# A change to a kernel

A Trainium2 kernel in Tile. Each change is traced through the code before it is run; then its result is given, and at the end why.

## The inputs

From the reference program:

~~~python
D_MODEL = 2048
BATCH = 1
SEQ = 256
DEPTH = 1
CHUNK = 64
EPS = 1e-6
NEG_INF = -1e30
GMLP_BLOCK = 128
GMLP_GROUPS = 8
GMLP_WIDTH = 1024
GMLP_GROUP_DIM = GMLP_WIDTH // GMLP_GROUPS
ATT_HEADS = 16
ATT_HEAD_DIM = 64
ATT_WIDTH = ATT_HEADS * ATT_HEAD_DIM
LEFT_CHUNKS = 8
BAND = LEFT_CHUNKS + 1
MAX_REL = 256
N_BRANCH = 2
IN_COLS = 2 * GMLP_WIDTH + 3 * ATT_WIDTH + N_BRANCH * D_MODEL
N_GROUPS = 4
EXPERTS_PER_GROUP = 8
TOP_K = 2
D_EXPERT = 512
N_MOD = 6
kernel_name = 'hybrid_gmlp_bandattn_hmoe_adaln'
_drawn_inputs = setup_inputs
def setup_inputs(seed: int = 0) -> dict:
    key = jax.random.key(seed)
    ks = jax.random.split(key, 24)
    f32 = jnp.float32
    L, D = DEPTH, D_MODEL
    def nrm(k, shape, scale):
        return jax.random.normal(k, shape, f32) * scale
    return {
        'x': nrm(ks[0], (BATCH, SEQ, D), 1.0),
        'c': nrm(ks[1], (BATCH, D), 1.0),
        'ada_w': nrm(ks[2], (L, D, N_MOD * D), 0.5 * D ** -0.5),
        'ada_b': nrm(ks[3], (L, N_MOD * D), 0.02),
        'norm1_g': 1.0 + nrm(ks[4], (L, D), 0.1),
        'w_in': nrm(ks[5], (L, D, IN_COLS), D ** -0.5),
        'gmlp_ln_g': 1.0 + nrm(ks[6], (L, GMLP_WIDTH), 0.1),
        'gmlp_ln_b': nrm(ks[7], (L, GMLP_WIDTH), 0.02),
        'gmlp_w_s': nrm(ks[8], (L, GMLP_GROUPS, GMLP_BLOCK, GMLP_BLOCK), GMLP_BLOCK ** -0.5),
        'gmlp_b_s': 1.0 + nrm(ks[9], (L, GMLP_GROUPS, GMLP_BLOCK), 0.1),
        'rel_bias': nrm(ks[10], (L, ATT_HEADS, 2 * MAX_REL + 1), 0.5),
        'w_branch_a': nrm(ks[11], (L, GMLP_WIDTH, D), GMLP_WIDTH ** -0.5),
        'w_branch_b': nrm(ks[12], (L, ATT_WIDTH, D), ATT_WIDTH ** -0.5),
        'w_out': nrm(ks[13], (L, D, D), D ** -0.5),
        'norm2_g': 1.0 + nrm(ks[14], (L, D), 0.1),
        'w_group': nrm(ks[15], (L, D, N_GROUPS), D ** -0.5),
        'w_expert': nrm(ks[16], (L, N_GROUPS, D, EXPERTS_PER_GROUP), D ** -0.5),
        'w1': nrm(ks[17], (L, N_GROUPS, EXPERTS_PER_GROUP, D, D_EXPERT), D ** -0.5),
        'w3': nrm(ks[18], (L, N_GROUPS, EXPERTS_PER_GROUP, D, D_EXPERT), D ** -0.5),
        'w2': nrm(ks[19], (L, N_GROUPS, EXPERTS_PER_GROUP, D_EXPERT, D), D_EXPERT ** -0.5),
        'final_g': 1.0 + nrm(ks[20], (D,), 0.1),
    }
def setup_inputs(seed=0):
    import zlib
    import numpy as np
    out = dict(_drawn_inputs(seed))
    spreads = {}
    factors = {'ada_b': 2.756,
     'gmlp_ln_g': 4.019,
     'gmlp_ln_b': 30.306,
     'gmlp_b_s': 4.245,
     'rel_bias': 3.328}
    for name, (base, spread) in spreads.items():
        noise = np.random.default_rng([zlib.crc32(name.encode()), seed]).standard_normal(out[name].shape)
        drawn = base * np.exp(spread * noise) if base else spread * noise
        out[name] = jnp.asarray(drawn.astype(out[name].dtype))
    for name, factor in factors.items():
        out[name] = (out[name] * factor).astype(out[name].dtype)
    return out
~~~

## The kernel

This version passes the check below. Parts that the changes do not touch are left out, as marked.

~~~python
import itertools
from contextlib import ExitStack
import concourse.bass as bass
import concourse.tile as tile
from concourse import mybir
from concourse.bass import ds
from concourse.masks import make_identity
from concourse._compat import with_exitstack
F32 = mybir.dt.float32
F32R = mybir.dt.float32r
I32 = mybir.dt.int32
AF = mybir.ActivationFunctionType
ALU = mybir.AluOpType
AX = mybir.AxisListType
P = 128
S = 256
NT = 2
D = 2048
ND = D // P
CH = 64
EPS = 1e-6
NEG = -1e30
GW = 1024
AW = 1024
H = 16
DH = 64
REL = 513
NG = 4
NE = 8
E = NG * NE
FE = 512
CAP = 64
PAIRS = 2 * S
CW = 1024
Q = 4
JQ = D // (Q * P)
BLOCKS = (4, 4, 4, 4)
PACE = (0.75, 1.0, 1.0, 0.8, 0.7, 0.7, 0.7)
OUT_CUTS = ((0, 1024), (1024, 512), (1536, 512))
@with_exitstack
def hybrid_block(
    ctx: ExitStack,
    tc: tile.TileContext,
    x: bass.AP,
    c: bass.AP,
    ada_w: bass.AP,
    ada_b: bass.AP,
    norm1_g: bass.AP,
    w_in: bass.AP,
    gmlp_ln_g: bass.AP,
    gmlp_ln_b: bass.AP,
    gmlp_w_s: bass.AP,
    gmlp_b_s: bass.AP,
    rel_bias: bass.AP,
    w_branch_a: bass.AP,
    w_branch_b: bass.AP,
    w_out: bass.AP,
    norm2_g: bass.AP,
    w_group: bass.AP,
    w_expert: bass.AP,
    w1: bass.AP,
    w3: bass.AP,
    w2: bass.AP,
    final_g: bass.AP,
    out: bass.AP,
):
    nc = tc.nc
    sb = ctx.enter_context(tc.tile_pool(name="sb", bufs=1))
    ps = ctx.enter_context(tc.tile_pool(name="ps", bufs=1, space=bass.MemoryType.PSUM))
    dr = ctx.enter_context(tc.tile_pool(name="dr", bufs=1, space=bass.MemoryType.DRAM))
    uid = [0]
    def T(shape, tag, dt=F32):
        uid[0] += 1
        return sb.tile(list(shape), dt, tag=tag, name=f"{tag}_{uid[0]}")
    class Ring:
        def __init__(self, tags):
            self.tags = list(tags)
            self.i = 0
        def next(self):
            self.i = (self.i + 1) % len(self.tags)
            return self.tags[self.i - 1]
        def sb(self, shape, dt=F32):
            return T(shape, self.next(), dt)
        def ps(self, shape=(P, 512)):
            uid[0] += 1
            t = self.next()
            return ps.tile(list(shape), F32, tag=t, name=f"{t}_{uid[0]}")
    raws = Ring(["r0", "r1", "r2", "r3"])
    split = T([P, 4, CW], "W", F32R)
    nsplit = [0]
    bk = Ring([f"b{i}" for i in range(7)])
    sk = Ring(["b7"])
    def load(shape, src):
        t = raws.sb(shape)
        nc.sync.dma_start(out=t, in_=src)
        return t
    pending = []
    def push(prepare, products):
        prepare()
        if pending:
            pending.pop()()
        pending.append(products)
    def drain():
        if pending:
            pending.pop()()
    sides = []
    def tick():
        for g in list(sides):
            if next(g, "end") == "end":
                sides.remove(g)
    def flush():
        drain()
        while sides:
            tick()
    ident = T([P, P], "ident")
    make_identity(nc, ident)
    ones = T([P, P], "ones")
    nc.vector.memset(ones, 1.0)
    mhalf = T([P, 2], "mhalf")
    nc.vector.memset(mhalf, -0.5)
# ... lines 121 to 130 left out
    ):
        nc.scalar.dma_start(out=rows[r0 : r0 + src.shape[0], :], in_=src)
        r0 += src.shape[0]
    for t in range(NT):
        nc.scalar.dma_start(out=xt[t], in_=x[0, t * P : (t + 1) * P, :])
    ws = [T([P, 4, P], "a0"), T([P, 4, P], "a1")]
    for i in range(2):
        nc.gpsimd.dma_start(out=ws[i], in_=gmlp_w_s[0, 4 * i : 4 * i + 4].rearrange("g t s -> t g s"))
    cps = bk.ps()
    nc.tensor.transpose(cps[:, 0:P], rows, ident)
    cols = T([P, P], "cols")
    nc.vector.tensor_copy(cols, cps[:, 0:P])
    sc = T([P, ND], "sc")
    nc.scalar.activation(sc, cols[:, 0:ND], AF.Silu)
    g1c = cols[:, 16:32]
    b_shift = cols[:, 32:48]
# ... lines 147 to 152 left out
    hl = T([P, ND, S], "dD", F32R)
    accs = Ring(["f0", "f4"])
    def ada_block(k0, n):
        w = n * P
        acc = accs.sb([P, 2, w])
        nj = 16 // n
        for j0 in range(0, ND, nj):
            rw = raws.sb([P, nj, 2, w])
            for m in range(2):
                nc.sync.dma_start(
                    out=rw[:, :, m, :],
                    in_=ada_w[
# ... lines 165 to 168 left out
            for jj in range(nj):
                j = j0 + jj
                if j == 0:
                    nc.vector.tensor_scalar(acc, rw[:, jj], sc[:, 0:1], None, op0=ALU.mult)
                else:
                    nc.vector.scalar_tensor_tensor(
                        out=acc, in0=rw[:, jj], scalar=sc[:, j : j + 1], in1=acc,
                        op0=ALU.mult, op1=ALU.add,
                    )
                yield
        ks = slice(k0, k0 + n)
        sums = T([P, 2, n], "sums")
        for m in range(2):
            tp = sk.ps()
            for i in range(n):
                nc.tensor.transpose(
                    tp[:, i * P : (i + 1) * P], acc[:, m, i * P : (i + 1) * P], ident
                )
            nc.vector.tensor_reduce(
                out=sums[:, m, :], in_=tp[:, 0:w].rearrange("p (a b) -> p a b", a=n), axis=AX.X, op=ALU.add
            )
        nc.vector.tensor_add(sh1[:, ks], sums[:, 0, :], b_shift[:, ks])
        nc.vector.tensor_add(sg1[:, ks], sums[:, 1, :], b_scale[:, ks])
        nc.vector.scalar_tensor_tensor(
            out=sg1[:, ks], in0=sg1[:, ks], scalar=1.0, in1=g1c[:, ks], op0=ALU.add, op1=ALU.mult
        )
        yield
        for j in range(k0, k0 + n):
            nc.scalar.activation(
                hx[:, j, :], hx[:, j, :], AF.Identity, bias=sh1[:, j : j + 1], scale=sg1[:, j : j + 1]
            )
            nc.scalar.copy(hh[:, j, :], hx[:, j, :])
            nc.vector.tensor_sub(hl[:, j, :], hx[:, j, :], hh[:, j, :].bitcast(F32))
            if j % 2 == 1:
                yield
    def inv_rms(ss, name):
        ve = T([P, NT], f"ve_{name}")
        nc.vector.tensor_scalar(ve, ss, 1.0 / D, EPS, op0=ALU.mult, op1=ALU.add)
        rs = T([P, NT], f"rs_{name}")
        nc.gpsimd.tensor_tensor(out=rs, in0=ve, in1=mhalf, op=ALU.pow)
        return rs
    first = ada_block(0, BLOCKS[0])
    ss1 = T([P, NT], "ss1")
    scr = T([P, D], "e2")
    for t in range(NT):
        nc.scalar.activation(scr, xt[t], AF.Square, accum_out=ss1[:, t : t + 1])
    rs1 = inv_rms(ss1, "n1")
    for t in range(NT):
        nc.scalar.activation(xt[t], xt[t], AF.Copy, scale=rs1[:, t : t + 1])
    for j in range(0, ND, 2):
        tp = bk.ps()
# ... lines 220 to 229 left out
        tp = bk.ps()
# ... lines 231 to 234 left out
    for _ in first:
        pass
    def run_steps(lh, ll, w, k0, n, c0, evac, with_ada=None, cw=CW, after=None):
        nhf = cw // 512
        npc = 4096 // cw
# ... lines 240 to 272 left out
                def prepare(wh=wh, wl=wl, src=rw[:, jj, :]):
                    nc.scalar.copy(wh, src)
                    nc.vector.tensor_sub(wl, src, wh.bitcast(F32))
                    if with_ada is not None:
                        next(with_ada, None)
                push(prepare, prods(k, wh, wl, k == k0 + n - 1))
    def lh_h(k):
        return hh[:, k, :]
    def ll_h(k):
        return hl[:, k, :]
# ... lines 283 to 294 left out
    )
    def home_evac(dst, func, begin, last):
        def f(t, hf, p):
            o = dst[:, t, hf * 512 : (hf + 1) * 512]
            if begin:
                nc.scalar.copy(o, p)
            else:
                nc.vector.tensor_add(o, o, p)
            if last and func is not None and hf == 1:
                nc.scalar.activation(dst[:, t, :], dst[:, t, :], func)
        return f
    def load_bias(dst, half):
        src = rel_bias[0, 8 * half : 8 * half + 8, :]
        nc.gpsimd.dma_start(
            out=dst,
            in_=bass.AP(tensor=src.tensor, offset=src.offset + 129, ap=[[1, P], [REL, 8], [1, S]]),
        )
    sum2 = T([P, 2, Q, JQ], "sum2")
    mod_state = {}
# ... lines 314 to 325 left out
        def fetch(i, q):
            what, m, half, tag = units[i]
            c0 = m * D + half * CW
            return load(
                [P, 4, CW],
                ada_w[0, q * 512 : (q + 1) * 512, c0 : c0 + CW].rearrange("(j p) n -> p j n", p=P),
            )
        def biased(i):
            return units[i][0] in ("gate1", "gate2") and i < len(units) - 1
        def start(i):
            what, m, half, tag = units[i]
            acc = accs[i] = T([P, CW], tag)
            if biased(i):
                c0 = m * D + half * CW
                nc.gpsimd.memset(acc, 0.0)
                nc.gpsimd.dma_start(out=acc[0:1, :], in_=ada_b[0:1, c0 : c0 + CW])
        pieces = [(i, q) for i in range(len(units)) for q in range(4)]
        fetched = []
        def ahead(n):
            for i, q in pieces[len(fetched) : n]:
                fetched.append(fetch(i, q))
# ... lines 347 to 409 left out
    def paced(g):
        due = 0.0
        while True:
            due += pace[0]
            while due >= 1.0:
                due -= 1.0
                if next(g, "end") == "end":
                    return
            yield
# ... lines 419 to 431 left out
        for c0, dst, func in homes:
# ... lines 433 to 441 left out
    bk = Ring([f"b{i}" for i in range(5)])
    sk = Ring([f"b{i}" for i in range(5, 8)])
# ... lines 444 to 579 left out
        live = [ga, gm]
# ... lines 581 to 600 left out
    GO = 2 * GW + 3 * AW
    gates = {}
    def gate_evac(i, half):
        def f(t, hf, p):
            if half not in gates:
                if half == 0:
                    g = T([P, 2, NT, CW], "dB")
                    gates[half] = [g[:, 0], g[:, 1]]
                else:
                    gates[half] = [T([P, NT, CW], "x0"), T([P, NT, CW], "x1")]
            nc.scalar.activation(gates[half][i][:, t, hf * 512 : (hf + 1) * 512], p, AF.Sigmoid)
        return f
    for half in range(2):
# ... lines 614 to 618 left out
    def mul_evac(g):
        def f(t, hf, p):
            o = g[0][:, t, hf * 512 : (hf + 1) * 512]
            nc.vector.tensor_mul(o, o, p)
        return f
    def merge_evac(g):
        def f(t, hf, p):
            cs = slice(hf * 512, (hf + 1) * 512)
            nc.vector.tensor_mul(g[1][:, t, cs], g[1][:, t, cs], p)
            nc.vector.tensor_add(g[0][:, t, cs], g[0][:, t, cs], g[1][:, t, cs])
        return f
# ... lines 630 to 646 left out
    def branch(w, half, lh, ll, evac, after):
        run_steps(lh, ll, w[0], 0, 8, half * CW, evac, with_ada=ada, after=after)
    R = type("Router", (), {})()
# ... lines 650 to 663 left out
    def reload_x():
        R.xa = T([P, NT, D], "dB")
        nc.scalar.dma_start(out=R.xa, in_=x[0].rearrange("(t p) d -> p t d", p=P))
        sides.append(router_setup())
    def perm(v):
        return v.rearrange("(q p j) -> p q j", q=Q, j=JQ)
    def local(shape):
        n = 1
        for k in shape[1:]:
            n *= k
        v = R.late[: shape[0], R.used : R.used + n]
        R.used += n
        if len(shape) == 3:
            v = v.rearrange("p (a b) -> p a b", a=shape[1])
        elif len(shape) == 4:
            v = v.rearrange("p (a b c) -> p a b c", a=shape[1], b=shape[2])
        return v
# ... lines 681 to 683 left out
    iotaD = T([P, P], "iotaD")
    def router_setup():
        R.late = T([P, 4096], "E")
# ... lines 687 to 739 left out
    for half in range(2):
# ... lines 741 to 749 left out
    sk = Ring(["b5", "b6"])
    uid[0] += 1
    pl = ps.tile([P, 512], F32, tag="b7", name=f"pl_{uid[0]}")
    ss2 = T([P, NT, Q], "ss2")
    tmps = Ring(["f2x", "f2y"])
    def split_x1(t, q):
        xv = R.xa[:, t, q * 512 : (q + 1) * 512].rearrange("a (p j) -> a j p", j=JQ)
        if q < 2:
            if (q, t) == (0, 0) or (q, t) == (1, 0):
                xq[q] = T([P, NT, 2, JQ, P], f"x{q}", F32R)
            h, l = xq[q][:, t, 0], xq[q][:, t, 1]
        else:
            i = (q - 2) * 4 + t * 2
            h, l = T([P, JQ, P], f"a{i}", F32R), T([P, JQ, P], f"a{i + 1}", F32R)
        nc.scalar.copy(h, xv)
        nc.vector.tensor_sub(l, xv, h.bitcast(F32))
        x1p[q, t] = (h, l)
    xq = {}
    x1p = {}
    def out_evac(c0, last):
        def f(t, hf, p):
            o = c0 + hf * 512
            q = o // 512
            cs = slice(o, o + 512)
            xa = R.xa
            tmp = tmps.sb([P, 512])
            nc.vector.tensor_mul(tmp, p, mod_state["gate1"][:, cs])
            nc.vector.tensor_add(xa[:, t, cs], xa[:, t, cs], tmp)
            nc.scalar.activation(tmp, xa[:, t, cs], AF.Square, accum_out=ss2[:, t, q : q + 1])
            if not last:
                deferred.append((t, q))
        return f
    deferred = []
    def split_later():
        while deferred:
            split_x1(*deferred.pop(0))
            yield
# ... lines 787 to 789 left out
        rts, xa, wr = R.rts, R.xa, R.wr
# ... lines 791 to 812 left out
    def lh_m(k):
        return mxT[0][:, k, :]
    def ll_m(k):
        return mxT[1][:, k, :]
    def after_out(c0, cw):
        def f():
            sides.append(itertools.chain(*[route(q) for q in range(c0 // 512, (c0 + cw) // 512)]))
            sides.append(split_later())
        return f
    pace[0] = PACE[6]
    for c0, cw in OUT_CUTS:
# ... lines 824 to 830 left out
    xa, iota, lT, tri, rdn, fold, brow = R.xa, R.iota, R.lT, R.tri, R.rdn, R.fold, R.brow
# ... lines 832 to 841 left out
    for t in range(NT):
# ... lines 843 to 845 left out
        )
    def first_max(dst, vals, n, mx, onehot=True):
        nc.vector.tensor_reduce(out=mx, in_=vals, axis=AX.X, op=ALU.max)
        nc.vector.tensor_tensor(out=dst, in0=vals, in1=mx.to_broadcast([P, NT, n]), op=ALU.is_equal)
        nc.vector.tensor_mul(dst, dst, rdn[:, 0:n].unsqueeze(1).to_broadcast([P, NT, n]))
        m2 = local([P, NT, 1])
        nc.vector.tensor_reduce(out=m2, in_=dst, axis=AX.X, op=ALU.max)
        if onehot:
            nc.vector.tensor_tensor(out=dst, in0=dst, in1=m2.to_broadcast([P, NT, n]), op=ALU.is_equal)
        return m2
    rsb = T([P, 2, NT, P], "f2y", F32R)
    for t in range(NT):
        nc.scalar.activation(rsb[:, 0, t, :], ones, AF.Copy, scale=rs2[:, t : t + 1])
    gmx = local([P, NT, 1])
    goh = local([P, NT, NG])
# ... lines 861 to 864 left out
    es = local([P, NT, NE])
    nc.vector.tensor_reduce(out=es, in_=esm.rearrange("p t g e -> p t e g"), axis=AX.X, op=ALU.add)
    m1 = local([P, NT, 1])
    oh1 = local([P, NT, NE])
    ix1 = first_max(oh1, es, NE, m1)
    nc.vector.scalar_tensor_tensor(
        out=es, in0=oh1, scalar=-3.0e38, in1=es, op0=ALU.mult, op1=ALU.add
    )
    m2 = local([P, NT, 1])
    ix2 = first_max(local([P, NT, NE]), es, NE, m2, onehot=False)
    base = local([P, NT, 1])
    nc.vector.tensor_scalar(base, gix, -8.0, 144.0, op0=ALU.mult, op1=ALU.add)
    ids = []
    hit = []
    pre = local([P, NT, E])
    iob = iota[:, 0:E].unsqueeze(1).to_broadcast([P, NT, E])
    for i, ix in enumerate((ix1, ix2)):
        d = local([P, NT, 1])
        nc.vector.tensor_sub(d, base, ix)
        ids.append(d.to_broadcast([P, NT, E]))
    pre2 = local([P, NT, E])
    nc.vector.tensor_tensor(out=pre, in0=iob, in1=ids[0], op=ALU.is_gt)
    nc.vector.tensor_tensor(out=pre2, in0=iob, in1=ids[1], op=ALU.is_gt)
    nc.vector.tensor_add(pre, pre, pre2)
    for i in range(2):
        a = local([P, NT, E])
        nc.vector.tensor_tensor(out=a, in0=iob, in1=ids[i], op=ALU.is_equal)
        hit.append(a)
    asg = T([P, NT, E], "asg")
    nc.vector.tensor_add(asg, hit[0], hit[1])
    ppos = sk.ps()
    p3 = ppos[:, 0 : 3 * E].rearrange("p (a e) -> p a e", a=3)
    for t in range(NT):
        nc.tensor.matmul(
            p3, ones, pre[:, t, :].unsqueeze(1).to_broadcast([P, 3, E]), start=(t == 0), stop=False
        )
    nc.tensor.matmul(ppos[:, E : 2 * E], tri, asg[:, 0, :], start=False, stop=False)
    nc.tensor.matmul(ppos[:, 2 * E : 3 * E], ones, asg[:, 0, :], start=False, stop=False)
    nc.tensor.matmul(ppos[:, 2 * E : 3 * E], tri, asg[:, 1, :], start=False, stop=True)
    for t in range(NT):
        nc.vector.scalar_tensor_tensor(
            out=rsb[:, 1, t, :], in0=ones, scalar=rs2[:, t : t + 1], in1=rsb[:, 0, t, :].bitcast(F32),
            op0=ALU.mult, op1=ALU.subtract,
        )
    pos = T([P, 3, E], "pos")
    nc.vector.tensor_copy(pos, p3)
    off = pos[:, 0, :]
    gpos = pos[:, 1:3, :]
    gp = local([P, NT, 2])
    for i in range(2):
        gs1 = local([P, NT, E])
        nc.vector.tensor_mul(gs1, gpos, hit[i])
        nc.vector.tensor_reduce(out=gp[:, :, i : i + 1], in_=gs1, axis=AX.X, op=ALU.add)
    Gm = T([P, NT, PAIRS], "f0", F32R)
    gt = T([P, PAIRS], "f2x")
    for t in range(NT):
        nc.vector.tensor_scalar(gt, iota, gp[:, t, 0:1], None, op0=ALU.is_equal)
        placed = nc.vector.scalar_tensor_tensor(
            out=Gm[:, t, :], in0=iota, scalar=gp[:, t, 1:2], in1=gt, op0=ALU.is_equal, op1=ALU.add
        )
    for t in range(NT):
        split_x1(t, 3)
    bk = Ring(["b0", "b1", "b2", "b3", "b4", "b7"])
    prs = sk.ps()
    for t in range(NT):
        for i in range(2):
            nc.tensor.matmul(
                prs, rsb[:, i, t, :], Gm[:, t, :], start=(t == 0 and i == 0), stop=(t == 1 and i == 1)
            )
    rsp = T([P, PAIRS], "f2x")
    nc.vector.tensor_copy(rsp, prs)
    Xg = []
    for q in range(Q):
        banks = []
        for j in range(JQ):
            pg = bk.ps()
            for t in range(NT):
                for i in range(2):
                    nc.tensor.matmul(
                        pg, x1p[q, t][i][:, j, :], Gm[:, t, :],
                        start=(t == 0 and i == 0), stop=(t == 1 and i == 1),
                    )
            banks.append(pg)
        if q < 2:
            g = T([P, JQ, PAIRS], f"x{q}")
            Xg.append([g[:, j, :] for j in range(JQ)])
        else:
            Xg.append([T([P, PAIRS], f"a{(q - 2) * 4 + j}") for j in range(JQ)])
        for j in range(JQ):
            dst = Xg[q][j]
            nc.vector.tensor_mul(dst, banks[j], rsp)
            nc.scalar.activation(
                dst, dst, AF.Identity, bias=sh2[:, q, j : j + 1], scale=sg2[:, q, j : j + 1]
            )
        if q < 2:
            Xg[q] = g
    with tc.issue_after(placed.ins):
        for _ in ada:
            pass
    offc = T([P, E], "offc")
    nc.vector.tensor_scalar(offc, off, float(PAIRS - CAP), None, op0=ALU.min)
    offi = T([1, E], "offi", I32)
    nc.vector.tensor_copy(offi, offc[0:1])
    wpos = T([P, NT, E], "wpos")
    nc.vector.tensor_tensor(
        out=wpos, in0=gpos, in1=offc.unsqueeze(1).to_broadcast([P, NT, E]), op=ALU.subtract
    )
    gex = local([P, NT, NG])
    nc.vector.tensor_tensor(
        out=gex, in0=lg[:, :, 0:NG], in1=gmx.to_broadcast([P, NT, NG]), op=ALU.subtract
    )
    nc.scalar.activation(gex, gex, AF.Exp)
# ... lines 977 to 979 left out
    gsm = local([P, NT, 1])
    nc.vector.tensor_reduce(out=gsm, in_=gex, axis=AX.X, op=ALU.add)
    ew = local([P, NT, 1])
    nc.vector.scalar_tensor_tensor(out=ew, in0=ed, scalar=1.0, in1=gsm, op0=ALU.add, op1=ALU.mult)
    nc.vector.reciprocal(ew, ew)
    nc.vector.tensor_mul(ed, ed, ew)
    comb = T([P, NT, E], "comb")
    nc.vector.tensor_mul(comb, hit[0], ew.to_broadcast([P, NT, E]))
    nc.vector.tensor_mul(hit[1], hit[1], ed.to_broadcast([P, NT, E]))
    nc.vector.tensor_add(comb, comb, hit[1])
    cnt = T([1, E], "cnt")
    nc.vector.tensor_sub(cnt[:, 0 : E - 1], off[0:1, 1:E], off[0:1, 0 : E - 1])
    nc.vector.tensor_scalar(
        cnt[:, E - 1 : E], off[0:1, E - 1 : E], -1.0, float(PAIRS), op0=ALU.mult, op1=ALU.add
    )
    mxc = T([1, 1], "mxc")
    nc.vector.tensor_reduce(out=mxc, in_=cnt, axis=AX.X, op=ALU.max)
    nc.vector.tensor_scalar(mxc, mxc, float(CAP), float(E), op0=ALU.is_gt, op1=ALU.mult)
    mxi = T([1, 1], "mxi", I32)
    nc.vector.tensor_copy(mxi, mxc)
    bk = Ring([f"b{i}" for i in range(6)])
    sk = Ring(["b6", "b7"])
    raws.tags = ["W", "dC", "dD", "E"] + raws.tags[raws.i :] + raws.tags[: raws.i]
    raws.i = 0
    xes = T([P, 2, ND, CAP], "e2")
    nxe = [0]
    def loads_of(a1, a3, a2, fine=False):
        p1 = a1.rearrange("(q p j) f -> p q j f", q=Q, j=JQ)
        p3 = a3.rearrange("(q p j) f -> p q j f", q=Q, j=JQ)
        p2 = a2.rearrange("(p j) d -> p j d", j=4)
        for half in range(2):
            if fine and half == 1:
                pair = [raws.sb([P, 2, JQ, FE]) for _ in range(2)]
                for q in range(2):
                    for w, src in zip(pair, (p1, p3)):
                        nc.sync.dma_start(out=w[:, q], in_=src[:, 2 + q])
                yield from pair
            else:
                for src in (p1, p3):
                    yield load([P, 2, JQ, FE], src[:, 2 * half : 2 * half + 2])
        for half in range(2):
            if fine:
                w = raws.sb([P, 4, CW])
                for c in range(2):
                    for a in range(2):
                        o = a * 512 + c * S
                        nc.sync.dma_start(
                            out=w[:, :, o : o + S], in_=p2[:, :, half * CW + o : half * CW + o + S]
                        )
                yield w
            else:
                yield load([P, 4, CW], p2[:, :, half * CW : (half + 1) * CW])
    def expert(weights, xe, slots, masks, shares, fine=False, squares=None):
        ac = T([P, 512], "f2y")
        act = ac[:, 0:S].rearrange("p (j q) -> p j q", j=4)
        sel = ac[:, S : 2 * S].rearrange("p (t q) -> p t q", t=NT)
        st = sk.ps()
        for t in range(NT):
            nc.vector.tensor_scalar(
                sel[:, t, :], iotaD, slots[t], masks[t], op0=ALU.is_equal, op1=ALU.mult
            )
            nc.tensor.transpose(st[:, t * P : (t + 1) * P], sel[:, t, :], ident)
        for t in range(NT):
            nc.tensor.matmul(st[:, S : S + 1], sel[:, t, :], shares[t], start=(t == 0), stop=(t == 1))
        sT = T([P, S], "sT", F32R)
        nc.scalar.copy(sT, st[:, 0:S])
        wsl = T([P, 1], "wsl")
        nc.scalar.copy(wsl, st[:, S : S + 1])
        pab = bk.ps()
        for half in range(2):
            wa = next(weights)
            wb = next(weights)
            for j in range(8):
                for a, w in enumerate((wa, wb)):
                    nc.tensor.matmul(
                        pab[a * CH : (a + 1) * CH, :], xe[:, 8 * half + j, :], w[:, j // JQ, j % JQ, :],
                        start=(half == 0 and j == 0), stop=(half == 1 and j == 7),
                    )
        ab = T([P, 4, P], "f2x")
        nc.scalar.copy(ab, pab.rearrange("q (p j) -> q j p", j=4))
        tp = sk.ps()
        for j in range(4):
            nc.tensor.transpose(tp[:, j * P : (j + 1) * P], ab[:, j, :], ident)
        tv = tp.rearrange("p (j q) -> p j q", j=4)
        nc.scalar.activation(act, tv[:, :, 0:CAP], AF.Silu)
        nc.vector.tensor_mul(act, act, tv[:, :, CAP:P])
        og = T([P, 2, 512], "f4")
        cw = S if fine else 512
        ohs = Ring(["f0", "f2x"] if fine else ["f0"])
        def second(b, w, c0):
            c = slice(c0, c0 + cw)
            po = bk.ps()
            for j in range(4):
                for a in range(2):
                    nc.tensor.matmul(
                        po[a * CH : (a + 1) * CH, 0:cw], act[:, j, :],
                        w[:, j, a * 512 + c0 : a * 512 + c0 + cw], start=(j == 0), stop=(j == 3),
                    )
            nc.vector.scalar_tensor_tensor(
                out=og[:, b, c], in0=po[:, 0:cw], scalar=wsl, in1=mod_state["gate2"][:, b, c],
                op0=ALU.mult, op1=ALU.mult,
            )
            oh = ohs.sb([P, 2, cw], F32R)
            for a in range(2):
                r = slice(a * CH, (a + 1) * CH)
                o = slice((1 - a) * CH, (2 - a) * CH)
                nc.scalar.copy(oh[r, a, :], og[r, b, c])
                nc.vector.tensor_sub(oh[o, a, :], og[r, b, c], oh[r, a, :].bitcast(F32))
            return b, c0, oh
        def add(b, c0, oh):
            for t in range(NT):
                for a in range(2):
                    pr = bk.ps()
                    nc.tensor.matmul(
                        pr[:, 0:cw], sT[:, t * P : (t + 1) * P], oh[:, a, :], start=True, stop=True
                    )
                    d0 = (2 * b + a) * 512 + c0
                    nc.vector.tensor_add(xa[:, t, d0 : d0 + cw], xa[:, t, d0 : d0 + cw], pr[:, 0:cw])
                    if squares is not None:
                        squares(t, d0, cw)
        parts = []
        for b in range(2):
            w = next(weights)
            for c0 in range(0, 512, cw):
                parts.append(second(b, w, c0))
                if len(parts) == len(ohs.tags):
                    add(*parts.pop(0))
        for part in parts:
            add(*part)
    def window(entry):
        o = nc.values_load(
            entry, engines=(mybir.EngineType.Pool,), min_val=0, max_val=PAIRS - CAP
        )
        xe = xes[:, nxe[0] % 2]
        nxe[0] += 1
        for q in range(Q):
            if q < 2:
                nc.gpsimd.tensor_copy(xe[:, JQ * q : JQ * q + JQ, :], Xg[q][:, :, ds(o, CAP)])
            else:
                for j in range(JQ):
                    nc.gpsimd.tensor_copy(xe[:, JQ * q + j, :], Xg[q][j][:, ds(o, CAP)])
        return xe
    def tile_columns(tab, e):
        return [tab[:, t, e : e + 1] for t in range(NT)]
    def routed(e, fine=False):
        g, k = divmod(e, NE)
        weights = loads_of(w1[0, g, k], w3[0, g, k], w2[0, g, k], fine)
        cols = [tile_columns(tab, e) for tab in (wpos, asg, comb)]
        return weights, window(offi[0:1, e : e + 1]), *cols
    for e in range(E - 1):
        expert(*routed(e))
    ssf = T([P, NT, D // S], "ssf")
    def squares(t, d0, n):
        for d in range(d0, d0 + n, S):
            nc.scalar.activation(
                sk.ps()[:, 0:S], xa[:, t, d : d + S], AF.Square, accum_out=ssf[:, t, d // S : d // S + 1]
            )
    last = routed(E - 1, fine=True)
    last = (iter(list(last[0])), *last[1:])
    held = raws.tags[raws.i % len(raws.tags) :] + raws.tags[: raws.i % len(raws.tags)]
    fg = T([P, D], held[0])
    nc.sync.dma_start(out=fg, in_=final_g.partition_broadcast(P))
    expert(*last, fine=True, squares=squares)
    nrun = nc.values_load(mxi[0:1, 0:1], min_val=0, max_val=E)
    w1f = w1[0].rearrange("g e d f -> (g e) d f")
    w3f = w3[0].rearrange("g e d f -> (g e) d f")
    w2f = w2[0].rearrange("g e f d -> (g e) f d")
    raws = Ring(held[1:3])
    with tc.For_i(0, nrun, 1) as i:
        gcol = T([P, NT, 1], "gcol")
        nc.vector.tensor_copy(gcol, gpos[:, :, ds(i, 1)])
        ccol = T([P, NT, 1], "ccol")
        nc.vector.tensor_copy(ccol, comb[:, :, ds(i, 1)])
        acol = T([P, NT, 1], "acol")
        nc.vector.tensor_copy(acol, asg[:, :, ds(i, 1)])
        ocol = T([P, 1], "ocol")
        nc.vector.tensor_copy(ocol, off[:, ds(i, 1)])
        for r in range(1, 4):
            wst = T([P, 1], "wst")
            nc.vector.tensor_scalar(
                wst, ocol, float(CAP * r), float(PAIRS - CAP), op0=ALU.add, op1=ALU.min
            )
            wsi = T([1, 1], "wsi", I32)
            nc.vector.tensor_copy(wsi, wst[0:1])
            xe = window(wsi[0:1, 0:1])
            slot = T([P, NT, 1], "slot")
            nc.vector.tensor_scalar(slot, gcol, wst, None, op0=ALU.subtract)
            lpos = T([P, NT, 1], "lpos")
            nc.vector.tensor_scalar(lpos, gcol, ocol, None, op0=ALU.subtract)
            mask = T([P, NT, 1], "mask")
            nc.vector.scalar_tensor_tensor(
                out=mask, in0=lpos, scalar=float(CAP * r), in1=acol, op0=ALU.is_ge, op1=ALU.mult
            )
            nc.vector.scalar_tensor_tensor(
                out=mask, in0=lpos, scalar=float(CAP * (r + 1)), in1=mask, op0=ALU.is_lt, op1=ALU.mult
            )
            weights = loads_of(
                w1f[ds(i, 1)].rearrange("a d f -> (a d) f"),
                w3f[ds(i, 1)].rearrange("a d f -> (a d) f"),
                w2f[ds(i, 1)].rearrange("a f d -> (a f) d"),
            )
            expert(
                weights, xe, *[[v[:, t, :] for t in range(NT)] for v in (slot, mask, ccol)],
                squares=squares if r == 3 else None,
            )
    sft = T([P, NT], "sft")
    nc.vector.tensor_reduce(out=sft, in_=ssf, axis=AX.X, op=ALU.add)
    rsf = inv_rms(sft, "nf")
    for t in range(NT):
        for lo, hi in ((0, 512), (512, 1024), (1024, 2048)) if t == 0 else ((0, 1024), (1024, 2048)):
            for c0 in range(lo, hi, 512):
                cs = slice(c0, c0 + 512)
                nc.vector.scalar_tensor_tensor(
                    out=xa[:, t, cs], in0=xa[:, t, cs], scalar=rsf[:, t : t + 1], in1=fg[:, cs],
                    op0=ALU.mult, op1=ALU.mult,
                )
            nc.sync.dma_start(out=out[0, t * P : (t + 1) * P, lo:hi], in_=xa[:, t, lo:hi])
_INS = ['x', 'c', 'ada_w', 'ada_b', 'norm1_g', 'w_in', 'gmlp_ln_g', 'gmlp_ln_b', 'gmlp_w_s', 'gmlp_b_s',
        'rel_bias', 'w_branch_a', 'w_branch_b', 'w_out', 'norm2_g', 'w_group', 'w_expert', 'w1', 'w3', 'w2',
        'final_g']
_OUTS = [((1, 256, 2048), 'float32')]
def kernel(**inputs):
    import numpy as _np
    import concourse.bacc as _bacc
    import concourse.tile as _tile
    from concourse import mybir as _mybir
    from concourse.bass_utils import run_bass_kernel_spmd as _run
    nc = _bacc.Bacc("TRN2", target_bir_lowering=False, num_devices=1)
    arrays, args = {}, []
    for name in _INS:
        a = _np.ascontiguousarray(inputs[name])
        arrays[f"in_{name}_dram"] = a
        args.append(nc.dram_tensor(f"in_{name}_dram", a.shape, _mybir.dt.from_np(a.dtype), kind="ExternalInput").ap())
    for i, (shape, dtype) in enumerate(_OUTS):
        dt = _mybir.dt.from_np(_np.dtype(dtype))
        args.append(nc.dram_tensor(f"out_{i}_dram", shape, dt, kind="ExternalOutput").ap())
    with _tile.TileContext(nc) as tc:
        hybrid_block(tc, *args)
    r = _run(nc, [arrays], core_ids=[0])
    return r.results[0]["out_0_dram"]
~~~

## The check

Each version is built for the chip and then run in the instruction-level simulator with its race detector on. The run must end, and the outputs must be finite and agree with the reference within bounds. A version can fail by a data race, a semaphore race, a deadlock, NaN or inf, wrong values, a read of memory that it has not written, or a refusal by the build. The simulator fills memory that was never written with NaN and refuses most reads of bytes that still belong to an earlier tile. Tile gives a tile its slot at its first write; tiles of one tag take their slots in the order in which the code first writes them, while other ready work may be reordered; a deadlock over slots is found when the kernel is built.

## Change 1, to the kernel above

~~~diff
--- before.py
+++ after.py
@@ -36,6 +36,7 @@
 JQ = D // (Q * P)
 BLOCKS = (4, 4, 4, 4)
 PACE = (0.75, 1.0, 1.0, 0.8, 0.7, 0.7, 0.7)
+GENERAL = E - 4
 OUT_CUTS = ((0, 1024), (1024, 512), (1536, 512))
 @with_exitstack
 def hybrid_block(
@@ -1018,7 +1019,7 @@
                 for src in (p1, p3):
                     yield load([P, 2, JQ, FE], src[:, 2 * half : 2 * half + 2])
         for half in range(2):
-            if fine:
+            if fine and half == 1:
                 w = raws.sb([P, 4, CW])
                 for c in range(2):
                     for a in range(2):
@@ -1029,83 +1030,145 @@
                 yield w
             else:
                 yield load([P, 4, CW], p2[:, :, half * CW : (half + 1) * CW])
-    def expert(weights, xe, slots, masks, shares, fine=False, squares=None):
-        ac = T([P, 512], "f2y")
-        act = ac[:, 0:S].rearrange("p (j q) -> p j q", j=4)
-        sel = ac[:, S : 2 * S].rearrange("p (t q) -> p t q", t=NT)
+    def pin(ins):
+        return tc.keep_in_program_order(ins)
+    def select(slots, masks, shares):
+        sel = T([P, NT, P], "f2y")
+        for t in range(NT):
+            pin(
+                nc.vector.tensor_scalar(
+                    sel[:, t, :], iotaD, slots[t], masks[t], op0=ALU.is_equal, op1=ALU.mult
+                )
+            )
+        return sel, shares
+    def turn(sel, shares, dt=F32R):
         st = sk.ps()
         for t in range(NT):
-            nc.vector.tensor_scalar(
-                sel[:, t, :], iotaD, slots[t], masks[t], op0=ALU.is_equal, op1=ALU.mult
+            pin(nc.tensor.transpose(st[:, t * P : (t + 1) * P], sel[:, t, :], ident))
+        for t in range(NT):
+            pin(
+                nc.tensor.matmul(
+                    st[:, S : S + 1], sel[:, t, :], shares[t], start=(t == 0), stop=(t == 1)
+                )
             )
-            nc.tensor.transpose(st[:, t * P : (t + 1) * P], sel[:, t, :], ident)
-        for t in range(NT):
-            nc.tensor.matmul(st[:, S : S + 1], sel[:, t, :], shares[t], start=(t == 0), stop=(t == 1))
-        sT = T([P, S], "sT", F32R)
-        nc.scalar.copy(sT, st[:, 0:S])
-        wsl = T([P, 1], "wsl")
-        nc.scalar.copy(wsl, st[:, S : S + 1])
-        pab = bk.ps()
-        for half in range(2):
-            wa = next(weights)
-            wb = next(weights)
-            for j in range(8):
-                for a, w in enumerate((wa, wb)):
+        sT = T([P, S], sts.next(), dt)
+        pin(nc.scalar.copy(sT, st[:, 0:S]))
+        wsl = T([P, 1], wsls.next())
+        pin(nc.scalar.copy(wsl, st[:, S : S + 1]))
+        return sT, wsl
+    def first_half(pab, half, weights, xe):
+        wa = next(weights)
+        wb = next(weights)
+        for j in range(8):
+            for a, w in enumerate((wa, wb)):
+                pin(
                     nc.tensor.matmul(
                         pab[a * CH : (a + 1) * CH, :], xe[:, 8 * half + j, :], w[:, j // JQ, j % JQ, :],
                         start=(half == 0 and j == 0), stop=(half == 1 and j == 7),
                     )
+                )
+    def hidden(pab):
         ab = T([P, 4, P], "f2x")
-        nc.scalar.copy(ab, pab.rearrange("q (p j) -> q j p", j=4))
+        pin(nc.scalar.copy(ab, pab.rearrange("q (p j) -> q j p", j=4)))
+        yield
         tp = sk.ps()
         for j in range(4):
-            nc.tensor.transpose(tp[:, j * P : (j + 1) * P], ab[:, j, :], ident)
+            pin(nc.tensor.transpose(tp[:, j * P : (j + 1) * P], ab[:, j, :], ident))
         tv = tp.rearrange("p (j q) -> p j q", j=4)
-        nc.scalar.activation(act, tv[:, :, 0:CAP], AF.Silu)
-        nc.vector.tensor_mul(act, act, tv[:, :, CAP:P])
-        og = T([P, 2, 512], "f4")
-        cw = S if fine else 512
-        ohs = Ring(["f0", "f2x"] if fine else ["f0"])
-        def second(b, w, c0):
-            c = slice(c0, c0 + cw)
-            po = bk.ps()
-            for j in range(4):
-                for a in range(2):
+        act = T([P, 4, CAP], "f2y")
+        pin(nc.scalar.activation(act, tv[:, :, 0:CAP], AF.Silu))
+        pin(nc.vector.tensor_mul(act, act, tv[:, :, CAP:P]))
+        yield act
+    def second(b, w, act, wsl, og, c0=0, cw=512):
+        po = bk.ps()
+        for j in range(4):
+            for a in range(2):
+                o = a * 512 + c0
+                pin(
                     nc.tensor.matmul(
-                        po[a * CH : (a + 1) * CH, 0:cw], act[:, j, :],
-                        w[:, j, a * 512 + c0 : a * 512 + c0 + cw], start=(j == 0), stop=(j == 3),
-                    )
+                        po[a * CH : (a + 1) * CH, 0:cw], act[:, j, :], w[:, j, o : o + cw],
+                        start=(j == 0), stop=(j == 3),
+                    )
+                )
+        pin(
             nc.vector.scalar_tensor_tensor(
-                out=og[:, b, c], in0=po[:, 0:cw], scalar=wsl, in1=mod_state["gate2"][:, b, c],
-                op0=ALU.mult, op1=ALU.mult,
+                out=og[:, b, c0 : c0 + cw], in0=po[:, 0:cw], scalar=wsl,
+                in1=mod_state["gate2"][:, b, c0 : c0 + cw], op0=ALU.mult, op1=ALU.mult,
             )
-            oh = ohs.sb([P, 2, cw], F32R)
+        )
+    def halves(b, og):
+        oh = T([P, 2, 512], "f0", F32R)
+        for a in range(2):
+            r = slice(a * CH, (a + 1) * CH)
+            o = slice((1 - a) * CH, (2 - a) * CH)
+            pin(nc.scalar.copy(oh[r, a, :], og[r, b, :]))
+            pin(nc.vector.tensor_sub(oh[o, a, :], og[r, b, :], oh[r, a, :].bitcast(F32)))
+        return oh
+    def add(b, oh, sT):
+        for t in range(NT):
             for a in range(2):
-                r = slice(a * CH, (a + 1) * CH)
-                o = slice((1 - a) * CH, (2 - a) * CH)
-                nc.scalar.copy(oh[r, a, :], og[r, b, c])
-                nc.vector.tensor_sub(oh[o, a, :], og[r, b, c], oh[r, a, :].bitcast(F32))
-            return b, c0, oh
-        def add(b, c0, oh):
+                pr = bk.ps()
+                pin(nc.tensor.matmul(pr, sT[:, t * P : (t + 1) * P], oh[:, a, :], start=True, stop=True))
+                d0 = (2 * b + a) * 512
+                pin(nc.vector.tensor_add(xa[:, t, d0 : d0 + 512], xa[:, t, d0 : d0 + 512], pr))
+    sts = Ring(["sT", "sU"])
+    wsls = Ring(["wsl", "wsm"])
+    late = []
+    def up_to_act(weights, xe, slots, masks, shares, dt=F32R):
+        sel = select(slots, masks, shares)
+        pab = bk.ps()
+        first_half(pab, 0, weights, xe)
+        if late:
+            late.pop(0)()
+        first_half(pab, 1, weights, xe)
+        steps = hidden(pab)
+        next(steps)
+        sT, wsl = turn(*sel, dt)
+        act = next(steps)
+        if late:
+            late.pop(0)()
+        return act, sT, wsl, T([P, 2, 512], "f4")
+    def expert(weights, *rest):
+        act, sT, wsl, og = up_to_act(weights, *rest)
+        for b in range(2):
+            second(b, next(weights), act, wsl, og)
+            if b == 0:
+                oh = halves(0, og)
+        def add0():
+            add(0, oh, sT)
+            late.insert(0, lambda oh=halves(1, og): add(1, oh, sT))
+        late.append(add0)
+    def settle():
+        while late:
+            late.pop(0)()
+    def last_expert(weights, *rest):
+        act, sT, wsl, og = up_to_act(weights, *rest, dt=F32)
+        for k, (b, c0, cw) in enumerate(PARTS):
+            if c0 == 0:
+                w = next(weights)
+            second(b, w, act, wsl, og, c0, cw)
             for t in range(NT):
                 for a in range(2):
+                    r = slice(a * CH, (a + 1) * CH)
                     pr = bk.ps()
-                    nc.tensor.matmul(
-                        pr[:, 0:cw], sT[:, t * P : (t + 1) * P], oh[:, a, :], start=True, stop=True
+                    pin(
+                        nc.tensor.matmul(
+                            pr[:, 0:cw], sT[r, t * P : (t + 1) * P], og[r, b, c0 : c0 + cw],
+                            start=True, stop=True,
+                        )
                     )
                     d0 = (2 * b + a) * 512 + c0
-                    nc.vector.tensor_add(xa[:, t, d0 : d0 + cw], xa[:, t, d0 : d0 + cw], pr[:, 0:cw])
-                    if squares is not None:
-                        squares(t, d0, cw)
-        parts = []
-        for b in range(2):
-            w = next(weights)
-            for c0 in range(0, 512, cw):
-                parts.append(second(b, w, c0))
-                if len(parts) == len(ohs.tags):
-                    add(*parts.pop(0))
-        for part in parts:
-            add(*part)
+                    pin(nc.vector.tensor_add(xa[:, t, d0 : d0 + cw], xa[:, t, d0 : d0 + cw], pr[:, 0:cw]))
+                    pin(
+                        nc.scalar.activation(
+                            sk.ps()[:, 0:cw], xa[:, t, d0 : d0 + cw], AF.Square,
+                            accum_out=ssf[:, t, 2 * k + a : 2 * k + a + 1],
+                        )
+                    )
+                    if k < len(PARTS) - 1:
+                        nc.gpsimd.tensor_mul(
+                            xa[:, t, d0 : d0 + cw], xa[:, t, d0 : d0 + cw], fg[:, d0 : d0 + cw]
+                        )
     def window(entry):
         o = nc.values_load(
             entry, engines=(mybir.EngineType.Pool,), min_val=0, max_val=PAIRS - CAP
@@ -1126,74 +1189,93 @@
         weights = loads_of(w1[0, g, k], w3[0, g, k], w2[0, g, k], fine)
         cols = [tile_columns(tab, e) for tab in (wpos, asg, comb)]
         return weights, window(offi[0:1, e : e + 1]), *cols
+    def general_path():
+        nonlocal raws
+        nrun = nc.values_load(mxi[0:1, 0:1], min_val=0, max_val=E)
+        w1f = w1[0].rearrange("g e d f -> (g e) d f")
+        w3f = w3[0].rearrange("g e d f -> (g e) d f")
+        w2f = w2[0].rearrange("g e f d -> (g e) f d")
+        everything = raws
+        raws = Ring([everything.next(), everything.next()])
+        with tc.For_i(0, nrun, 1) as i:
+            gcol = T([P, NT, 1], "gcol")
+            nc.vector.tensor_copy(gcol, gpos[:, :, ds(i, 1)])
+            ccol = T([P, NT, 1], "ccol")
+            nc.vector.tensor_copy(ccol, comb[:, :, ds(i, 1)])
+            acol = T([P, NT, 1], "acol")
+            nc.vector.tensor_copy(acol, asg[:, :, ds(i, 1)])
+            ocol = T([P, 1], "ocol")
+            nc.vector.tensor_copy(ocol, off[:, ds(i, 1)])
+            for r in range(1, 4):
+                wst = T([P, 1], "wst")
+                nc.vector.tensor_scalar(
+                    wst, ocol, float(CAP * r), float(PAIRS - CAP), op0=ALU.add, op1=ALU.min
+                )
+                wsi = T([1, 1], "wsi", I32)
+                nc.vector.tensor_copy(wsi, wst[0:1])
+                xe = window(wsi[0:1, 0:1])
+                slot = T([P, NT, 1], "slot")
+                nc.vector.tensor_scalar(slot, gcol, wst, None, op0=ALU.subtract)
+                lpos = T([P, NT, 1], "lpos")
+                nc.vector.tensor_scalar(lpos, gcol, ocol, None, op0=ALU.subtract)
+                mask = T([P, NT, 1], "mask")
+                nc.vector.scalar_tensor_tensor(
+                    out=mask, in0=lpos, scalar=float(CAP * r), in1=acol, op0=ALU.is_ge, op1=ALU.mult
+                )
+                nc.vector.scalar_tensor_tensor(
+                    out=mask, in0=lpos, scalar=float(CAP * (r + 1)), in1=mask, op0=ALU.is_lt, op1=ALU.mult
+                )
+                weights = loads_of(
+                    w1f[ds(i, 1)].rearrange("a d f -> (a d) f"),
+                    w3f[ds(i, 1)].rearrange("a d f -> (a d) f"),
+                    w2f[ds(i, 1)].rearrange("a f d -> (a f) d"),
+                )
+                expert(weights, xe, *[[v[:, t, :] for t in range(NT)] for v in (slot, mask, ccol)])
+                settle()
+        raws = everything
+        raws.i -= 2
+    PARTS = ((0, 0, 512), (1, 0, S), (1, S, S))
+    ssf = T([P, NT, 2 * len(PARTS)], "ssf")
     for e in range(E - 1):
-        expert(*routed(e))
-    ssf = T([P, NT, D // S], "ssf")
-    def squares(t, d0, n):
-        for d in range(d0, d0 + n, S):
-            nc.scalar.activation(
-                sk.ps()[:, 0:S], xa[:, t, d : d + S], AF.Square, accum_out=ssf[:, t, d // S : d // S + 1]
-            )
+        parts = routed(e)
+        if e == GENERAL:
+            parts = (iter(list(parts[0])), *parts[1:])
+            settle()
+            general_path()
+        expert(*parts)
     last = routed(E - 1, fine=True)
-    last = (iter(list(last[0])), *last[1:])
-    held = raws.tags[raws.i % len(raws.tags) :] + raws.tags[: raws.i % len(raws.tags)]
-    fg = T([P, D], held[0])
-    nc.sync.dma_start(out=fg, in_=final_g.partition_broadcast(P))
-    expert(*last, fine=True, squares=squares)
-    nrun = nc.values_load(mxi[0:1, 0:1], min_val=0, max_val=E)
-    w1f = w1[0].rearrange("g e d f -> (g e) d f")
-    w3f = w3[0].rearrange("g e d f -> (g e) d f")
-    w2f = w2[0].rearrange("g e f d -> (g e) f d")
-    raws = Ring(held[1:3])
-    with tc.For_i(0, nrun, 1) as i:
-        gcol = T([P, NT, 1], "gcol")
-        nc.vector.tensor_copy(gcol, gpos[:, :, ds(i, 1)])
-        ccol = T([P, NT, 1], "ccol")
-        nc.vector.tensor_copy(ccol, comb[:, :, ds(i, 1)])
-        acol = T([P, NT, 1], "acol")
-        nc.vector.tensor_copy(acol, asg[:, :, ds(i, 1)])
-        ocol = T([P, 1], "ocol")
-        nc.vector.tensor_copy(ocol, off[:, ds(i, 1)])
-        for r in range(1, 4):
-            wst = T([P, 1], "wst")
-            nc.vector.tensor_scalar(
-                wst, ocol, float(CAP * r), float(PAIRS - CAP), op0=ALU.add, op1=ALU.min
-            )
-            wsi = T([1, 1], "wsi", I32)
-            nc.vector.tensor_copy(wsi, wst[0:1])
-            xe = window(wsi[0:1, 0:1])
-            slot = T([P, NT, 1], "slot")
-            nc.vector.tensor_scalar(slot, gcol, wst, None, op0=ALU.subtract)
-            lpos = T([P, NT, 1], "lpos")
-            nc.vector.tensor_scalar(lpos, gcol, ocol, None, op0=ALU.subtract)
-            mask = T([P, NT, 1], "mask")
-            nc.vector.scalar_tensor_tensor(
-                out=mask, in0=lpos, scalar=float(CAP * r), in1=acol, op0=ALU.is_ge, op1=ALU.mult
-            )
-            nc.vector.scalar_tensor_tensor(
-                out=mask, in0=lpos, scalar=float(CAP * (r + 1)), in1=mask, op0=ALU.is_lt, op1=ALU.mult
-            )
-            weights = loads_of(
-                w1f[ds(i, 1)].rearrange("a d f -> (a d) f"),
-                w3f[ds(i, 1)].rearrange("a d f -> (a d) f"),
-                w2f[ds(i, 1)].rearrange("a f d -> (a f) d"),
-            )
-            expert(
-                weights, xe, *[[v[:, t, :] for t in range(NT)] for v in (slot, mask, ccol)],
-                squares=squares if r == 3 else None,
-            )
+    fgr = T([1, D], "x1")
+    nc.gpsimd.dma_start(out=fgr, in_=final_g[None, :] if len(final_g.shape) == 1 else final_g)
+    fg = T([P, D], "x0")
+    def spread_fg():
+        for c0 in range(0, D, 512):
+            pr = bk.ps()
+            pin(nc.tensor.matmul(pr, ones[0:1, :], fgr[:, c0 : c0 + 512], start=True, stop=True))
+            pin(nc.scalar.copy(fg[:, c0 : c0 + 512], pr))
+    before = late[0]
+    def before_and_fg():
+        before()
+        spread_fg()
+    late[0] = before_and_fg
+    last_expert(*last)
     sft = T([P, NT], "sft")
     nc.vector.tensor_reduce(out=sft, in_=ssf, axis=AX.X, op=ALU.add)
     rsf = inv_rms(sft, "nf")
     for t in range(NT):
-        for lo, hi in ((0, 512), (512, 1024), (1024, 2048)) if t == 0 else ((0, 1024), (1024, 2048)):
-            for c0 in range(lo, hi, 512):
-                cs = slice(c0, c0 + 512)
-                nc.vector.scalar_tensor_tensor(
-                    out=xa[:, t, cs], in0=xa[:, t, cs], scalar=rsf[:, t : t + 1], in1=fg[:, cs],
-                    op0=ALU.mult, op1=ALU.mult,
-                )
-            nc.sync.dma_start(out=out[0, t * P : (t + 1) * P, lo:hi], in_=xa[:, t, lo:hi])
+        r = rsf[:, t : t + 1]
+        wide = xa[:, t, 0:CW]
+        b1 = xa[:, t, CW:D].rearrange("p (a c) -> p a c", a=2)
+        fg1 = fg[:, CW:D].rearrange("p (a c) -> p a c", a=2)
+        if t == 0:
+            nc.scalar.activation(wide, wide, AF.Copy, scale=r)
+        else:
+            nc.vector.tensor_scalar(wide, wide, r, None, op0=ALU.mult)
+        nc.sync.dma_start(out=out[0, t * P : (t + 1) * P, 0:CW], in_=wide)
+        nc.vector.scalar_tensor_tensor(
+            out=b1[:, :, S:], in0=b1[:, :, S:], scalar=r, in1=fg1[:, :, S:], op0=ALU.mult, op1=ALU.mult
+        )
+        nc.scalar.activation(b1[:, :, 0:S], b1[:, :, 0:S], AF.Copy, scale=r)
+        nc.scalar.dma_start(out=out[0, t * P : (t + 1) * P, CW:D], in_=xa[:, t, CW:D])
 _INS = ['x', 'c', 'ada_w', 'ada_b', 'norm1_g', 'w_in', 'gmlp_ln_g', 'gmlp_ln_b', 'gmlp_w_s', 'gmlp_b_s',
         'rel_bias', 'w_branch_a', 'w_branch_b', 'w_out', 'norm2_g', 'w_group', 'w_expert', 'w1', 'w3', 'w2',
         'final_g']
~~~

### Trace

1. Hunks in order.
- `GENERAL = E - 4` is 28, a new constant.
- `loads_of`: only half 1 of w2 is loaded in pieces when `fine`.
- `expert` is split into `select`, `turn`, `first_half`, `hidden`, `second`, `halves`, `add`, with a queue `late` of deferred adds. Nearly every instruction goes through `pin`, that is `tc.keep_in_program_order`. Tags: f2y (sel, act), f2x (ab), f0 (oh), f4 (og), sT/sU, wsl/wsm; banks from `bk` (b0 to b5) and `sk` (b6, b7).
- `last_expert`: fp32 scatter over `PARTS`, squares into `ssf`, multiply by `fg` on GpSimd.
- `general_path`: the overflow loop, moved before expert 28.
- Tail: `fgr` in x1, `fg` in x0, `spread_fg` hooked into `late[0]`, new final scaling and output DMAs.

2. `loads_of(fine)`. The pieces cover columns `a*512 + c*256` for a, c in 0..1, all of 0..1023. `last_expert` calls `next(weights)` where `c0 == 0`, so at k=0 and k=1, and k=2 reuses w. Six loads per expert stay six. This closes.

3. SBUF tags through one expert. f2y: sel is written in `select` and read in `turn`; act is first written after `turn`; the next sel comes after both `second` calls have read act. f0: `halves(0)` is written after `second(0)`; `halves(1, og)` is evaluated inside `add0` after `add(0, oh, sT)` has read the first. f4: og of e is last read there, before og of e+1 is written. sT of e is still needed in `add1`, after `turn` of e+1, but that one writes sU. No tag is demanded before its earlier readers have been issued.

4. The `late` queue. Expert 0: `late` is empty, and at its end `late=[add0]`. Expert 1: after `first_half(pab, 0, ...)`, pop runs `add0`, which inserts `add1`; after act, pop runs `add1`; the end appends the new `add0`. So at `before = late[0]` the entry is the `add0` of expert 30, and it is the only entry. This closes.

5. Banks for an ordinary expert: can an open `pab` be reached by the ring? Let `pab` take tag n of six. It stays open from `first_half(0)` through `first_half(1)` until `pin(nc.scalar.copy(ab, pab...))`. Between them `add0` takes NT*2 = 4 banks, n+1 to n+4. None is n. `add1` then takes n+5, n, n+1, n+2; the use of n comes after the copy into ab has been issued. Five live tags of six fit. This closes for experts 1 to 30.

6. Banks for the last expert. `late[0] = before_and_fg`, popped at the same point, between `first_half(pab, 0, ...)` and `first_half(pab, 1, ...)`. `before()` takes n+1 to n+4. `spread_fg` then loops `for c0 in range(0, D, 512)`, four trips, each with `pr = bk.ps()`:
- c0=0: n+5
- c0=512: n+6, which modulo 6 is n, the tag of `pab`
- c0=1024: n+1
- c0=1536: n+2

The ring in force is `bk = Ring([f"b{i}" for i in range(6)])`, and no later line rebinds it. The pool is `ps` with `bufs=1`, so tag n has one slot.

7. Can the second trip wait harmlessly? Its first write is `pin(nc.tensor.matmul(pr, ones[0:1, :], fgr[...]))`. It needs the slot of `pab`, which is released only when all accessors of `pab` are finished: the 16 matmuls of `first_half(pab, 1, ...)` and the copy to `ab`. Those matmuls are written after `late.pop(0)()`, on the same TensorE queue, and are themselves pinned. Without pinning, the scheduler might issue them ahead of the blocked matmul. With `keep_in_program_order` on both sides, the later matmuls cannot pass it. The spread matmul waits for `pab` to be released; `pab` waits for matmuls behind the spread matmul. That is a cycle over a slot, independent of data and timing.

8. Checking the count once more for `pab` being taken earlier or elsewhere: `up_to_act` says `pab = bk.ps()`, `first_half(pab, 0, weights, xe)`, `if late: late.pop(0)()`. `turn` and `hidden` use `sk`, so they do not shift `bk`. 1 + 4 + 4 = 9 banks of a ring of 6, with the first still open. The count stands.

9. Scatter of the last expert. `sT[r, ...]` and `og[r, ...]` start at the same partition, 0 or 64, both F32, K=64. The old `oh[o, a, :]` placed the low part on the other half against the same `sT`, so both halves of sT carry the same selection. Destination `(2*b+a)*512+c0` matches the weight column `a*512+c0`. Legal and equivalent.

10. `ssf` is `[P, NT, 6]`, index `2*k+a` in 0..5, all written for both t. GpSimd multiplies k=0 (columns 0:1024) and k=1 (the first 256 of each half of 1024:2048) by fg, in SBUF only. The tail scales those by r alone and applies `fg1[:, :, S:]` to the rest. Each column gets fg once.

11. `fg` in x0 and `fgr` in x1 replace Xg[0] and Xg[1]. Their last reader is `window` of expert 31, issued in `routed(E - 1, fine=True)` before these tiles. No cycle there.

12. `general_path`. `raws.i` before it is 29*6 mod 8 = 6; the two tags taken are 6 and 7, and `raws.i -= 2` from 0 gives -2, after which `next` yields tags[6]. Correct. However, `window` for expert 28 has already filled `xes[:, 0]`, and the loop uses windows 29, 30, 31, whose second goes into slot 0 before expert 28 reads it. That would give wrong values if `nrun` is 32. `nrun` is nonzero only if some expert holds more than 64 of 512 pairs over 32 experts; the average is 16, so it is likely zero here.

13. Weighing. The overflow overwrite depends on the routing and would show only in values. The bank cycle of step 7 depends on no input and stands before any run, since slots are assigned at build. What `keep_in_program_order` does in detail is not printed; its name and its use on every TensorE instruction concerned give the cycle. The forecast is a deadlock over the PSUM slot of `pab`, at the second trip of `spread_fg`.

Verdict before the run: it deadlocks (chance of passing: 7 in 100).

### Result

The version deadlocked.

~~~text
DeadlockException: Deadlock detected!
Tile b0_1453_9856 (needed by I-9857, InstMatmult from kernel.py::1253) is waiting for a slot of tag 'b0' of pool 'ps' (bufs=1); all of that tag's slots are held by b0_1444_9815.
If the tiles on a line above must be live at the same time, raise bufs= for their tag or give some of them another tag.
  line 1298, in kernel: with _tile.TileContext(nc) as tc:
~~~

## Trying a fix

Steps 6 and 7 found it: `b0_1444_9815` is the last expert's `pab`, and `b0_1453_9856` is the second `pr` of `spread_fg`, needed by matmul I-9857. The spread needs banks outside `bk`; b6 and b7 are idle there. Step 12's window overwrite is mended too.

~~~diff
--- before.py
+++ after.py
@@ -1214,4 +1214,5 @@
                 wsi = T([1, 1], "wsi", I32)
                 nc.vector.tensor_copy(wsi, wst[0:1])
+                nxe[0] = 1
                 xe = window(wsi[0:1, 0:1])
                 slot = T([P, NT, 1], "slot")
@@ -1250,5 +1251,5 @@
     def spread_fg():
         for c0 in range(0, D, 512):
-            pr = bk.ps()
+            pr = sk.ps()
             pin(nc.tensor.matmul(pr, ones[0:1, :], fgr[:, c0 : c0 + 512], start=True, stop=True))
             pin(nc.scalar.copy(fg[:, c0 : c0 + 512], pr))
~~~

The four spread tiles alternate over b6 and b7. Expert 30's users of those banks come earlier in the code, and `turn` takes its tile only afterwards, so no open tile is met. `pab` now sees only four further `bk` tiles while open. Overflow windows stay in half 1 of `xes`, leaving expert 28's half 0 intact. A hidden fault in the new scatter or tail remains possible, but the recount found none. Chance of passing: 85 in 100.

The patched version passed the check.

The run confirms that the build now finds slots for every tile and that the values hold; the patched version was not run on a chip. The bank line cures the fault and gives up the deeper rotation of `bk` for the spread. By the code, calling `spread_fg` before `last_expert` takes `pab` would also do; no run tried it. No run tested `nxe[0] = 1` alone; it keeps overflow windows in half 1, giving up their alternation.

## Why change 1 failed

A PSUM tag of a pool with `bufs=1` serves a new tile only after every accessor of the old one. On one pinned queue an accumulating tile must therefore not meet its own tag again while matmuls into it are still to be written, if the new tile's first write stands on that queue, since those matmuls cannot pass the one that waits.

Before the change, nothing drew from `bk` between the two halves of `pab`. The adds came after its copy to `ab`, and `fg` came by DMA and used no bank.

On a chip. The build stops while the instructions are being ordered, so no program exists and nothing reaches a chip.

The trace in hindsight. The forecast before the first run was right. Step 6 decided it with the count, and step 7 supplied the cycle. Step 7 rests partly on `keep_in_program_order`, whose body is not printed; the deadlock agrees with that reading.

Step 12 names a second fault: the loop's second window overwrites `xes[:, 0]` before expert 28 reads it, if `nrun` is 32. The failing run stopped at build and could not show it. The patched version keeps the loop's windows in the other half, but its pass does not show whether the loop ran, so that case stays argued from the code.

To carry over. When deferred work is hooked between the first and last matmul of an accumulating PSUM tile, count every ring allocation made while that tile is open, including any newly appended to the hook. With `bufs=1` and pinned order, an allocation that wraps to the open tile's tag deadlocks the build if its first write stands ahead of matmuls into the open tile on the same queue.
